# A change to a kernel

A Trainium2 kernel in raw Bass. Each change is traced through the code before it is run; then its result is given, and at the end why.

## The inputs

From the reference program:

~~~python
D_MODEL = 1024
BATCH = 1
SEQ = 512
DEPTH = 1
GRID_W = 64
CTX_LEN = 256
GLA_HEADS = 4
GLA_DK = 64
GLA_DV = 128
GLA_KEY = GLA_HEADS * GLA_DK
GLA_VAL = GLA_HEADS * GLA_DV
GLA_RANK = 16
GLA_CHUNK = 64
GATE_NORMALIZER = 16.0
POOL_WINDOWS = (2, 4, 8, 16)
POOL_GROUPS = 4
POOL_CH = 128
POOL_WIDTH = POOL_GROUPS * POOL_CH
N_BRANCHES = 2
N_EXPERTS = 16
D_EXPERT = 1024
EC_CAPACITY = 2
EPS = 1e-6
CTX_COLS = (GLA_KEY, GLA_VAL, GLA_RANK, GLA_RANK)
N_CTX_COLS = GLA_KEY + GLA_VAL + 2 * GLA_RANK
ALL_COLS = (N_CTX_COLS, GLA_KEY, GLA_VAL, POOL_WIDTH, N_BRANCHES * D_MODEL)
D_IN = N_CTX_COLS + GLA_KEY + GLA_VAL + POOL_WIDTH + N_BRANCHES * D_MODEL
DEPTH_2 = 2
HEAD_DIM = 64
ROPE_THETA = 10000.0
NORM_EPS = 1e-6
QUERY_BLOCK = 128
N_MEM = 256
SWA_HEADS = 8
SWA_KV_HEADS = 2
SWA_WINDOW = 128
NSA_HEADS = 8
NSA_KV_GROUPS = 2
NSA_CMP_BLOCK = 32
NSA_CMP_STRIDE = 16
NSA_SEL_BLOCK = 64
NSA_N_SEL = 16
NSA_WINDOW = 512
NSA_FORCE_BONUS = 1e4
MLA_HEADS = 8
N_BRANCH = 3
def setup_inputs(seed=0):
    out = dict(first_inputs(seed))
    for name, value in second_inputs(seed + 1).items():
        if name != "x":
            out[name + "_2"] = value
    return out
def setup_inputs(seed=0):
    import zlib
    import numpy as np
    out = dict(_drawn_inputs(seed))
    spreads = {}
    factors = {'ctx': 2.72,
     'c_ctx': 3.761,
     'norm1_g': 6.382,
     'norm2_g': 7.023,
     'b_decay': 6.935,
     'gla_norm_g': 8.0,
     'swa_sinks_2': 5.187,
     'nsa_pe_k_2': 8.0,
     'nsa_pe_v_2': 2.712,
     'mla_q_norm_2': 4.65,
     'mla_kv_norm_2': 2.802,
     'norm_xattn_2': 3.425}
    for name, (base, spread) in spreads.items():
        noise = np.random.default_rng([zlib.crc32(name.encode()), seed]).standard_normal(out[name].shape)
        drawn = base * np.exp(spread * noise) if base else spread * noise
        out[name] = jnp.asarray(drawn.astype(out[name].dtype))
    for name, factor in factors.items():
        out[name] = (out[name] * factor).astype(out[name].dtype)
    return out
~~~

## The kernel

This version passes the check below. Parts that the changes do not touch are left out, as marked.

~~~python
from contextlib import ExitStack
import concourse.bass as bass
from concourse import mybir
import numpy as np
F32 = mybir.dt.float32
I32 = mybir.dt.int32
U32 = mybir.dt.uint32
ALU = mybir.AluOpType
ACT = mybir.ActivationFunctionType
AX = mybir.AxisListType
P = 128
T, D, CTX, MEM = 512, 1024, 256, 256
KD, TT = D // P, T // P
DKH, DV, CHUNK = 64, 128, 64
WINDOWS = (2, 4, 8, 16)
ROWS, COLS = T // 64, 64
E, CAP, FE = 16, 2 * T // 16, 1024
LAYERS = 2
HEADS, HD = 8, 64
NCMP = (T - 32) // 16 + 1
FF = 2816
NFF = FF // P
MLA_D, MLA_R, MLA_C = 96, 384, 256
# ... lines 24 to 35 left out
def numbered(stages):
    first, n = {}, 0
    for name, count in stages:
        first[name] = n
# ... lines 40 to 46 left out
LAY, N_LAY = numbered([
    ("rms_mix", 1), ("a_fm", 10), ("v", 4), ("ot0", 4), ("merge0", 16),
    ("kcvc", 2), ("b_fm", 12), ("cmp", 4), ("ot1", 4), ("merge1", 16),
    ("kr", 2), ("lat", 5), ("rms_q", 1), ("rms_kv", 1), ("q_fm", 16), ("k_fm", 8), ("v_mla", 4),
    ("ot2", 4), ("merge2", 16), ("out", 8),
    ("rms_x", 1), ("rms_m", 1), ("xq", 4), ("xk", 4), ("xv", 2), ("ot3", 4), ("xo", 8),
# ... lines 53 to 58 stand in the diff
        if j + 1 < n:
            order.append(("raw", j + 1))
        order.append(("perm", j))
    return order
def columns(parts):
    at, n = {}, 0
    for name, width in parts:
        at[name] = (n, width)
        n += width
# ... lines 68 to 77 left out
def constants():
# ... lines 79 to 87 left out
    perm = np.zeros((P, P), np.float32)
# ... lines 89 to 91 left out
    perm = np.zeros((P, P), np.float32)
# ... lines 93 to 124 left out
def two_blocks(nc, stream, xT_d, ctxT_d, memT_d, pos_d, cst_d, cs1_d, cse_d, inv_d, pr1_d, pr2_d, out_d):
    ctx = ExitStack()
    with ctx:
# ... lines 128 to 141 left out
        bank = ctx.enter_context(nc.psum_tensor("bank", [P, 8, 512], F32))
# ... lines 143 to 145 left out
        def carve(n, dims=None, **sizes):
            a = arena[:, where[0]:where[0] + n]
            where[0] += n
            assert where[0] <= ARENA, where[0]
            return a.rearrange(dims, **sizes) if dims else a
# ... lines 151 to 201 left out
        cosT, sinT, cosM, sinM = [carve(T) for _ in range(4)]
        pr2 = carve(N_PR2)
        Q = carve(4096, "p (m t) -> p m t", m=8)
        K = carve(4096, "p (m t) -> p m t", m=8)
        V = carve(2048)
        vtok = V[:, 0:TT * 408].rearrange("p (m n) -> p m n", m=TT)
        vmla = V.rearrange("p (m n) -> p m n", m=TT)
        lat = carve(3072, "p (m t) -> p m t", m=6)
# ... lines 210 to 216 stand in the diff
        cmpb = carve(32 * NCMP, "p (j c) -> p j c", j=32)
        cmp1 = carve(4 * 32, "p (b n) -> p b n", b=4)
        vcmp = carve(P)
        small = carve(6 * 8, "p (a n) -> p a n", a=6)
        nmax, nbias, den, esink, rden, coef = [small[:, i, :] for i in range(6)]
        nsink = carve(8)
        act_ff = arena[:, N_PR2 + 4 * T:N_PR2 + 4 * T + NFF * T].rearrange("p (f t) -> p f t", f=NFF)
        hm = y[:, 0:4, :].rearrange("p k t -> p (k t)").rearrange("p (k t) -> p k t", k=KD)
        mem = lat[:, 0:4, :].rearrange("p k t -> p (k t)").rearrange("p (k t) -> p k t", k=KD)
        def c_(name):
            o, w = CST[name]
            return cst[:, o:o + w]
# ... lines 229 to 246 left out
        made2, taken2 = sem("made2"), sem("taken2")
        c2_zero, c2_ready = sem("c2_zero"), sem("c2_ready")
        squared, summed = sem("squared"), sem("summed")
        rstd_made = sem("rstd_made")
        h_made = sem("h_made")
# ... lines 252 to 274 left out
        x_made = sem("x_made")
        ang_made, sin_made = sem("ang_made"), sem("sin_made")
        layer_done = sem("layer_done")
        scored, biased, exped, cmp_masked = sem("scored"), sem("biased"), sem("exped"), sem("cmp_masked")
        turned, turned_out, pv_made, o_taken = sem("turned"), sem("turned_out"), sem("pv_made"), sem("o_taken")
# ... lines 280 to 286 left out
        class Numbers:
            def __init__(self, first, made_sem, taken_sem, base):
                self.first, self.made_sem, self.taken_sem, self.base = first, made_sem, taken_sem, base
            def no(self, name, t=0):
                return self.first[name] + t
            def bank(self, n):
                return bank[:, BANK0 + n % BANKS, :]
            def wait_made(self, eng, n):
                eng.wait_ge(self.made_sem, self.base + n + 1)
            def wait_taken(self, eng, n):
                eng.wait_ge(self.taken_sem, self.base + n + 1)
        def units():
            out = []
            for qt in range(TT):
                for hh in range(HEADS):
                    g, t = hh // 4, hh % 4
# ... lines 303 to 309 stand in the diff
                for branch in range(3):
# ... lines 311 to 317 stand in the diff
                                     v=[vcmp[0:NCMP, :]], vc=64 * g)
                        else:
                            u.update(q=Q[r, 4 + t, P * qt:P * qt + P], k=K[r, branch - 1, 0:P * (qt + 1)],
                                     nk=P * (qt + 1), kind="causal", vc=64 * g,
                                     v=[vtok[:, j, P * branch:P * branch + P] for j in range(qt + 1)])
                        out.append(u)
# ... lines 324 to 337 stand in the diff
                u["n"] = i
                u["nb"] = -(-u["nk"] // P)
                u["w"] = 128 if u["sec"] == 3 else 64
            return out
        UNITS = units()
        N_UNITS = len(UNITS)
        SECTION = [[u for u in UNITS if u["sec"] == s] for s in range(4)]
        N_CMPU = sum(u["kind"] == "cmp" for u in UNITS)
        cmp_no = {u["n"]: i for i, u in enumerate(u for u in UNITS if u["kind"] == "cmp")}
# ... lines 347 to 359 left out
        def _(pe):
# ... lines 361 to 397 left out
                    pe.drain().then_inc(slot_read, n)
            def begin(n):
# ... lines 400 to 408 stand in the diff
            def gemm_tok(n0, lhs, count, nk, width):
                quads = [W[0].tile(4) for _ in range(nk)]
                for m in range(count):
                    b = begin(n0 + m)
                    for k in range(nk):
                        ins = mm(b[:, 0:width], lhs(k, m), quads[k][:, 0:width], k == 0, k == nk - 1)
                    ins.then_inc(N[0].made_sem, 1)
                release()
            def rms_sum(n, sq0, nk, width=T):
                b = begin(n)
                for k in range(nk):
                    pe.wait_ge(squared, sq0 + k + 1)
# ... lines 421 to 436 left out
            for i in range(3):
                N[0].wait_taken(pe, n1("ada", i))
                b = begin(n1("adaT", i))
                for q in range(4):
                    ins = pe.transpose(b[:, P * q:P * q + P], adar[:, i, P * q:P * q + P], c_("ident"))
                ins.then_inc(made1, 1)
            rms_sum(n1("rms_x"), 0, KD)
# ... lines 444 to 452 stand in the diff
                    b = begin(n + i)
                    for k in range(KD):
# ... lines 455 to 460 left out
            gemm(n1("q", 0), xh, KD)
# ... lines 462 to 536 left out
            for hh in range(4):
                b = begin(n1("rms_o", hh))
                pe.wait_ge(o_squared, hh + 1)
                mm(b, c_("ones"), osq[:, hh, :], True, True).then_inc(made1, 1)
# ... lines 541 to 554 left out
            pe.wait_ge(h_made, 3 * KD)
# ... lines 556 to 629 left out
            with pe.Fori(0, LAYERS) as l:
                W[0] = Weights(l * (SLOTS_LAYER // RING) + (SLOTS_ONE + E * SLOTS_EXPERT) // RING)
                N[0] = Numbers(LAY, made2, taken2, l * N_LAY)
# ... lines 633 to 642 stand in the diff
                            mm(b[0:m, :], c_(perm)[0:m, 0:m], raw(j)[0:m], True, True).then_inc(made2, 1)
# ... lines 644 to 650 stand in the diff
                            if s >= 3:
                                pe.wait_ge(exped, ub + n - 2)
                            mm(bank[:, n % 3, 0:u["nk"]], u["q"], u["k"], True, True).then_inc(scored, 1)
                        if 2 <= s <= len(us) + 1:
                            u = us[s - 2]
                            n = u["n"]
                            pe.wait_ge(exped, ub + n + 1)
                            if u["kind"] == "cmp":
                                pe.wait_ge(cmp_masked, l * N_CMPU + cmp_no[n] + 1)
                            if s - 2 >= 2:
                                pe.wait_ge(turned_out, ub + n - 1)
                            for b in range(u["nb"]):
                                w = min(P, u["nk"] - P * b)
# ... lines 664 to 682 stand in the diff
                            b = bank[:, 7, :]
                            pe.wait_ge(tok_done, l * 16 + 4 * sec + qt + 1)
                            for k in range(4):
                                ins = pe.transpose(b[:, P * k:P * k + P], otok[:, qt % 2, P * k:P * k + P], c_("ident"))
                            ins.then_inc(made2, 1)
                    N[0].wait_taken(pe, no(f"ot{sec}", 3))
                def merge(b_no):
# ... lines 690 to 698 stand in the diff
                merge(0)
                gemm(no("kcvc", 0), xh, KD)
                gemm(no("kcvc", 1), xh, KD)
                rope("b_fm", 6, xh, KD, "perm", lambda j: (Q[:, j, :] if j < 4 else K[:, j - 4, :]))
                for i in range(2):
                    b = begin(no("cmp", i))
                    pe.wait_ge(blocks_made, l * 2 + i + 1)
                    for j in range(32):
                        ins = mm(b[:, 0:NCMP], W[0].tile(), cmpb[:, j, :], j == 0, j == 31)
# ... lines 708 to 711 left out
                mm(b[:, 0:NCMP], p2("w2k"), cmp1[:, 0, 0:NCMP], True, True).then_inc(made2, 1)
                b = begin(no("cmp", 3))
                mm(b[0:NCMP, 0:P], cmp1[:, 1, 0:NCMP], p2("w2v"), True, True).then_inc(made2, 1)
                N[0].wait_taken(pe, no("cmp", 3))
# ... lines 716 to 720 left out
                mm(b, c_("permM"), lat[:, 5, :], True, True).then_inc(made2, 1)
# ... lines 722 to 726 left out
                rope("q_fm", 8, lambda k: lat[:, k, :], 3, "permM", lambda j: Q[:, j, :])
                for j in range(8):
                    gemm(no("k_fm", j), lambda k: lat[:, 3 + k, :], 2)
# ... lines 730 to 733 left out
                N[0].wait_taken(pe, no("merge2", 15))
                for t in range(8):
# ... lines 736 to 744 stand in the diff
                N[0].wait_taken(pe, no("xv", 1))
                attend(3)
# ... lines 747 to 755 stand in the diff
                    gemm(no("down", t), lambda k: act_ff[:, k, :], NFF)
                W[0].finish(TILES_LAYER, SLOTS_LAYER)
# ... lines 758 to 763 stand in the diff
            pe.drain().then_inc(made1, 1)
        @block.scalar
        def _(act):
# ... lines 767 to 774 left out
            def squares(src, nk, base, width=T, ready=None):
                for k in range(nk):
                    if ready is not None:
                        ready(k)
                    n = base + k
                    if not (isinstance(n, int) and n < 2):
                        act.wait_ge(summed, n - 1)
                    act.activation(sq[:, k % 2, 0:width], src(k), ACT.Square).then_inc(squared, 1)
            def inv_root(N, n, slot_, features, width=T):
                N.wait_made(act, n)
                act.activation(rstd[:, slot_, 0:width], N.bank(n)[:, 0:width], ACT.Ln, bias=c_("eps"),
                               scale=1.0 / features).then_inc(N.taken_sem, 1)
# ... lines 787 to 798 left out
            for d in range(4):
# ... lines 800 to 804 left out
                act.activation(las[:, 1, :], las[:, 1, :], ACT.Ln, bias=1.0).then_inc(la_log, 1)
# ... lines 806 to 814 left out
                act.activation(kd, las[:, 2, :], ACT.Exp, scale=-s).then_inc(expo_out, 1)
# ... lines 816 to 822 left out
            for hh in range(4):
# ... lines 824 to 830 left out
                act.activation(rstd[:, hh % 2, :], rstd[:, hh % 2, :], ACT.Exp, scale=-0.5).then_inc(rstd_o, 1)
# ... lines 832 to 842 left out
            squares(lambda k: x[:, k, :], KD, 2 * KD, ready=lambda k: N.wait_taken(act, n1("out", k)))
# ... lines 844 to 854 left out
            squares(lambda k: x[:, k, :], KD, 3 * KD, ready=lambda k: N.wait_taken(act, n1("scatter", k)))
            inv_root(N, n1("rms_f"), 0, D)
            for i, (s_, c_t) in enumerate(((sinT, cosT), (sinM, cosM))):
                act.wait_ge(ang_made, i + 1)
                act.activation(c_t, s_, ACT.Sin, scale=0.5)
                act.activation(s_, s_, ACT.Sin).then_inc(sin_made, 1)
            with act.Fori(0, LAYERS) as l:
                N = Numbers(LAY, made2, taken2, l * N_LAY)
                no = N.no
                ub = l * N_UNITS
# ... lines 865 to 871 stand in the diff
                            act.wait_ge(biased, ub + n + 1)
                            if s >= 3:
                                act.wait_ge(turned, ub + n - 2)
                            if u["sink"] is not None:
# ... lines 876 to 902 stand in the diff
                attend(0)
                gates(N, "merge0", 8, ACT.Sigmoid, 0)
                N.wait_taken(act, no("b_fm", 11))
                for i in range(2):
                    N.wait_made(act, no("cmp", i))
                    act.activation(cmp1[:, i, 0:NCMP], N.bank(no("cmp", i))[:, 0:NCMP], ACT.Silu
                                   ).then_inc(taken2, 1)
# ... lines 910 to 912 left out
                squares(lambda k: lat[:, k, :], 3, sq0 + 8, ready=lambda k: N.wait_taken(act, no("lat", k)))
                for k in range(2):
                    N.wait_taken(act, no("lat", 3 + k))
                    act.wait_ge(summed, sq0 + 11)
# ... lines 917 to 922 left out
                for k in range(KD):
                    N.wait_taken(act, no("out", k))
                    act.wait_ge(summed, sq0 + 13 + k - (1 if k >= 2 else min(k, 1)) if k >= 2 else sq0 + 13)
                    act.activation(sq[:, k % 2, :], x[:, k, :], ACT.Square).then_inc(squared, 1)
                act.wait_ge(loaded_mem, l * 16 + 16)
                squares(lambda k: mem[:, k, :], KD, sq0 + 21, MEM)
                inv_root(N, no("rms_x"), 0, D)
                inv_root(N, no("rms_m"), 1, D, MEM)
                attend(3)
# ... lines 932 to 939 stand in the diff
            act.activation(rstd[:, 0, :], rstd[:, 0, :], ACT.Exp, scale=-0.5).then_inc(rstd_made, 1)
            for k in range(KD):
# ... lines 942 to 945 left out
        def _(pool):
# ... lines 947 to 950 left out
            for g, w in enumerate(WINDOWS):
# ... lines 952 to 956 left out
                while s < w:
                    dst = pa[at][:, 0:640].rearrange("p (r c) -> p r c", r=ROWS)
# ... lines 959 to 974 left out
                while s < w:
                    dst = base[at]
# ... lines 977 to 986 left out
        def _(dve):
# ... lines 988 to 990 left out
            def take(N, n, out, src=None, m=P, width=512):
                N.wait_made(dve, n)
                dve.tensor_copy(out, N.bank(n)[0:m, 0:width] if src is None else src).then_inc(N.taken_sem, 1)
# ... lines 994 to 1009 left out
            for i in range(3):
                n = n1("adaT", i)
                N.wait_made(dve, n)
                dve.tensor_tensor(mods[:, 16 * i:16 * i + 16, :].rearrange("p (j q) c -> p j q c", j=4),
                                  N.bank(n).rearrange("p (q j r) -> p j q r", q=4, j=4)[:, :, :, 0:2],
                                  p1("ada_b")[:, 16 * i:16 * i + 16].rearrange("p (j q c) -> p j q c", j=4, c=1)
                                  .to_broadcast([P, 4, 4, 2]), ALU.add).then_inc(taken1, 1)
# ... lines 1017 to 1049 left out
            for d in range(4):
# ... lines 1051 to 1074 left out
                mid, last = (31, 63) if d < 2 else (32, 0)
# ... lines 1076 to 1125 left out
            def merge(N, name, t, i, first, gate_no):
# ... lines 1127 to 1134 left out
                else:
                    dve.tensor_tensor(tmp[:, :], half, N.bank(n), ALU.mult)
                    dr()
                    dve.tensor_tensor(y[:, t, :], y[:, t, :], tmp[:, :], ALU.add).then_inc(N.taken_sem, 2)
# ... lines 1139 to 1141 left out
            for t in range(8):
                n = n1("out", t)
                N.wait_made(dve, n)
                dve.scalar_tensor_tensor(out=x[:, t, :], in0=N.bank(n), scalar=mods[:, 16 + t, 0:1], in1=x[:, t, :],
                                         op0=ALU.mult, op1=ALU.add).then_inc(taken1, 1)
# ... lines 1147 to 1222 left out
            for t in range(8):
                n = n1("scatter", t)
                N.wait_made(dve, n)
                dve.scalar_tensor_tensor(out=x[:, t, :], in0=N.bank(n), scalar=mods[:, 40 + t, 0:1], in1=x[:, t, :],
                                         op0=ALU.mult, op1=ALU.add).then_inc(taken1, 1)
# ... lines 1228 to 1239 left out
            for i, (s_, c_t, f, sg_) in enumerate(((sinT, cosT, "freq", "sign"), (sinM, cosM, "freqM", "signM"))):
# ... lines 1241 to 1251 left out
                dve.tensor_scalar(s_, s_, c_(sg_), None, ALU.mult)
                dve.tensor_tensor(c_t, c_t, c_t, ALU.mult)
                dr()
                dve.tensor_scalar(c_t, c_t, -2.0, 1.0, ALU.mult, ALU.add)
                dr()
            with dve.Fori(0, LAYERS) as l:
                N = Numbers(LAY, made2, taken2, l * N_LAY)
# ... lines 1259 to 1272 stand in the diff
                        else:
                            dve.tensor_tensor(rope2, N.bank(n), sin_, ALU.mult)
                            dr()
# ... lines 1276 to 1342 stand in the diff
                dve.wait_ge(loaded_pr2, l * 16 + 16)
                dve.tensor_scalar(nsink, p2("sinks"), -1.0, None, ALU.mult)
# ... lines 1345 to 1351 stand in the diff
                dve.wait_ge(sgate_made, l + 1)
                attend(0)
# ... lines 1354 to 1356 left out
                take(N, no("kcvc", 0), K[:, 2, :])
                take(N, no("kcvc", 1), K[:, 3, :])
                dr()
                def blocks(i, name):
                    src = K[:, 2 + i, :]
                    win = bass.AP(tensor=src.tensor, offset=src.offset, ap=[list(src.ap[0]), [1, 32], [16, NCMP]])
                    dve.tensor_tensor(cmpb, win, p2(name).rearrange("p (j o) -> p j o", o=1)
# ... lines 1364 to 1370 stand in the diff
                take(N, no("cmp", 3), vcmp[0:NCMP, :], m=NCMP, width=P)
                attend(1)
# ... lines 1373 to 1375 left out
                take(N, n, lat[:, 5, :])
                dr()
                dve.tensor_tensor(rope1[:, 0, :], lat[:, 5, :], cosM, ALU.mult)
                N.wait_made(dve, no("kr", 1))
                dve.tensor_tensor(rope2, N.bank(no("kr", 1)), sinM, ALU.mult)
                dr()
                dve.tensor_tensor(lat[:, 5, :], rope1[:, 0, :], rope2, ALU.add).then_inc(taken2, 1)
                for j in range(5):
                    take(N, no("lat", j), lat[:, j, :])
                for j in range(8):
                    dve.tensor_copy(K[64:96, j, :], lat[64:96, 5, :])
                dve.wait_ge(rstd_made, rs + 3)
# ... lines 1388 to 1394 stand in the diff
                    take(N, no("v_mla", m), vmla[:, m, :])
# ... lines 1396 to 1412 stand in the diff
                    take(N, no("xv", m), vmla[:, m, :])
                attend(3)
                residual("xo")
                dve.wait_ge(rstd_made, rs + 6)
                norm(lambda k: x[:, k, :], lambda k: h[:, k, :], lambda k: p2("norm_ffn", k), 0, KD, inc=h_made)
                for f in range(NFF):
                    n = no("gu", 2 * f + 1)
# ... lines 1420 to 1427 stand in the diff
H_ONE, H_LAYER = 3 * KD, 4 * KD
R_ONE, R_LAYER = 4, 6
# ... lines 1430 to 1510 left out
        for hh in range(HEADS):
            fm(w["mla_w_q_b_2"][l], MLA_D * hh, 3, MLA_D)
        for hh in range(HEADS):
# ... lines 1514 to 1584 left out
~~~

## The check

Each version is built for the chip and then run in the instruction-level simulator with its race detector on. The run must end, and the outputs must be finite and agree with the reference within bounds. A version can fail by a data race, a semaphore race, a deadlock, NaN or inf, wrong values, a read of memory that it has not written, or a refusal by the build. The simulator fills memory that was never written with NaN and refuses most reads of bytes that still belong to an earlier tile.

## Change 1, to the kernel above

~~~diff
--- before.py
+++ after.py
@@ -53,6 +53,7 @@
     ("rms_f", 1), ("gu", 2 * NFF), ("down", 8)])
 BANKS = 3
 BANK0 = 5
+LAST_DOWN = max(t for t in range(8) if (LAY["down"] + t) % BANKS == 0)
 def rope_order(n):
     order = [("raw", 0)]
     for j in range(n):
@@ -210,7 +211,7 @@
         OT = carve(2048, "p (m t) -> p m t", m=4)
         otok = carve(1024, "p (b n) -> p b n", b=2)
         probs = carve(3 * T, "p (b n) -> p b n", b=3)
-        probsT = carve(2 * T, "p (b n) -> p b n", b=2)
+        probsT = carve(3 * T, "p (b n) -> p b n", b=3)
         rope1 = carve(2 * T, "p (b n) -> p b n", b=2)
         rope2 = carve(T)
         sgate = carve(TT * 24, "p (m n) -> p m n", m=TT)
@@ -303,7 +304,7 @@
                     r = slice(64 * g, 64 * g + 64)
                     k0 = max(0, qt - 1)
                     out.append(dict(sec=0, qt=qt, h=hh, q=Q[r, t, P * qt:P * qt + P], k=K[r, 0, P * k0:P * (qt + 1)],
-                                    nk=P * (qt + 1 - k0), scale=1.0, kind="window",
+                                    nk=P * (qt + 1 - k0), kind="window",
                                     v=[vtok[:, j, 0:P] for j in range(k0, qt + 1)], vc=64 * g, sink=hh,
                                     gate=None, first=True, col=64 * hh, last=hh == HEADS - 1))
             for qt in range(TT):
@@ -311,7 +312,7 @@
                     for hh in range(HEADS):
                         g, t = hh // 4, hh % 4
                         r = slice(64 * g, 64 * g + 64)
-                        u = dict(sec=1, qt=qt, h=hh, scale=1.0, sink=None, gate=(qt, 3 * hh + branch),
+                        u = dict(sec=1, qt=qt, h=hh, sink=None, gate=(qt, 3 * hh + branch),
                                  first=branch == 0, col=64 * hh, last=branch == 2 and hh == HEADS - 1)
                         if branch == 0:
                             u.update(q=Q[r, t, P * qt:P * qt + P], k=cmp1[r, 2, 0:NCMP], nk=NCMP, kind="cmp",
@@ -324,14 +325,14 @@
             for qt in range(TT):
                 for hh in range(HEADS):
                     out.append(dict(sec=2, qt=qt, h=hh, q=Q[0:MLA_D, hh, P * qt:P * qt + P],
-                                    k=K[0:MLA_D, hh, 0:P * (qt + 1)], nk=P * (qt + 1), scale=MLA_D ** -0.5,
+                                    k=K[0:MLA_D, hh, 0:P * (qt + 1)], nk=P * (qt + 1),
                                     kind="causal", v=[vmla[:, j, P * (hh // 2):P * (hh // 2) + P] for j in range(qt + 1)],
                                     vc=64 * (hh % 2),
                                     sink=None, gate=None, first=True, col=64 * hh, last=hh == HEADS - 1))
             for qt in range(TT):
                 for hh in range(4):
                     out.append(dict(sec=3, qt=qt, h=hh, q=Q[:, hh, P * qt:P * qt + P], k=K[:, hh, 0:MEM], nk=MEM,
-                                    scale=P ** -0.5, kind="full",
+                                    kind="full",
                                     v=[vmla[:, j, P * hh:P * hh + P] for j in range(2)], vc=0,
                                     sink=None, gate=None, first=True, col=P * hh, last=hh == 3))
             for i, u in enumerate(out):
@@ -400,9 +401,11 @@
                 if n >= BANKS:
                     N[0].wait_taken(pe, n - BANKS)
                 return N[0].bank(n)
-            def gemm(n, rhs, nk, width=T, m=P):
+            def gemm(n, rhs, nk, width=T, m=P, normed=None):
                 b = begin(n)
                 for k in range(nk):
+                    if normed is not None:
+                        pe.wait_ge(h_made, normed + k + 1)
                     ins = mm(b[0:m, 0:width], W[0].tile(), rhs(k), k == 0, k == nk - 1)
                 ins.then_inc(N[0].made_sem, 1)
                 release()
@@ -444,9 +447,9 @@
             rms_sum(n1("rms_c"), KD, KD, CTX)
             xh = lambda k: h[:, k, :]
             ch = lambda k: hc[:, k, :]
+            for g in range(4):
+                gemm(n1("pool", g), xh, KD, normed=0 if g == 0 else None)
             pe.wait_ge(h_made, 2 * KD)
-            for g in range(4):
-                gemm(n1("pool", g), xh, KD)
             def gemm2(n):
                 ws = [W[0].tile() for _ in range(KD)]
                 for i, (src, w) in enumerate(((xh, T), (ch, CTX))):
@@ -633,10 +636,10 @@
                 no = N[0].no
                 ub = l * N_UNITS
                 sq0 = l * SQ_LAYER + SQ_ONE
-                def rope(name, n_tiles, rhs, nk, perm, raw, m=P):
+                def rope(name, n_tiles, rhs, nk, perm, raw, m=P, normed=None):
                     for i, (what, j) in enumerate(rope_order(n_tiles)):
                         if what == "raw":
-                            gemm(no(name, i), rhs, nk)
+                            gemm(no(name, i), rhs, nk, normed=normed if i == 0 else None)
                         else:
                             b = begin(no(name, i))
                             N[0].wait_taken(pe, no(name, rope_order(n_tiles).index(("raw", j))))
@@ -644,7 +647,7 @@
                 def attend(sec):
                     us = SECTION[sec]
                     first = us[0]["n"]
-                    for s in range(len(us) + 4):
+                    for s in range(len(us) + 5):
                         if s < len(us):
                             u = us[s]
                             n = u["n"]
@@ -664,19 +667,19 @@
                                 ins = pe.transpose(bank[0:w, 3 + n % 2, P * b:P * b + P],
                                                    probs[:, n % 3, P * b:P * b + w], c_("ident"))
                             ins.then_inc(turned, 1)
-                        if 3 <= s <= len(us) + 2:
-                            u = us[s - 3]
+                        if 4 <= s <= len(us) + 3:
+                            u = us[s - 4]
                             n = u["n"]
                             pe.wait_ge(turned_out, ub + n + 1)
-                            if s - 3 >= 2:
+                            if s - 4 >= 2:
                                 pe.wait_ge(o_taken, ub + n - 1)
                             for b in range(u["nb"]):
                                 w = min(P, u["nk"] - P * b)
                                 ins = mm(bank[:, 5 + n % 2, 0:P],
-                                         probsT[0:w, n % 2, P * b:P * b + P], u["v"][b], b == 0, b == u["nb"] - 1)
+                                         probsT[0:w, n % 3, P * b:P * b + P], u["v"][b], b == 0, b == u["nb"] - 1)
                             ins.then_inc(pv_made, 1)
-                        if s >= 4 and us[s - 4]["last"]:
-                            qt = us[s - 4]["qt"]
+                        if s >= 5 and us[s - 5]["last"]:
+                            qt = us[s - 5]["qt"]
                             n = no(f"ot{sec}", qt)
                             if qt >= 1:
                                 N[0].wait_taken(pe, n - 1)
@@ -690,9 +693,10 @@
                     for t in range(8):
                         gemm(no(f"merge{b_no}", 2 * t), xh, KD)
                         gemm(no(f"merge{b_no}", 2 * t + 1), lambda k: OT[:, k, :], 4)
+                pe.wait_ge(x_made, l * KD + LAST_DOWN + 1)
                 rms_sum(no("rms_mix"), sq0, KD)
-                pe.wait_ge(h_made, l * H_LAYER + H_ONE + KD)
-                rope("a_fm", 5, xh, KD, "perm", lambda j: (Q[:, j, :] if j < 4 else K[:, 0, :]))
+                hb = l * H_LAYER + H_ONE
+                rope("a_fm", 5, xh, KD, "perm", lambda j: (Q[:, j, :] if j < 4 else K[:, 0, :]), normed=hb)
                 gemm_tok(no("v"), lambda k, m: h[:, k, P * m:P * m + P], TT, KD, 408)
                 N[0].wait_taken(pe, no("v", 3))
                 attend(0)
@@ -736,9 +740,9 @@
                     gemm(no("out", t), lambda k: y[:, k, :], KD)
                 rms_sum(no("rms_x"), sq0 + 13, KD)
                 rms_sum(no("rms_m"), sq0 + 21, KD, MEM)
-                pe.wait_ge(h_made, l * H_LAYER + H_ONE + 3 * KD)
                 for j in range(4):
-                    gemm(no("xq", j), xh, KD)
+                    gemm(no("xq", j), xh, KD, normed=hb + KD if j == 0 else None)
+                pe.wait_ge(h_made, hb + 3 * KD)
                 for j in range(4):
                     gemm(no("xk", j), lambda k: hm[:, k, :], KD, MEM)
                 gemm_tok(no("xv"), lambda k, m: hm[:, k, P * m:P * m + P], 2, KD, 512)
@@ -747,9 +751,8 @@
                 for t in range(8):
                     gemm(no("xo", t), lambda k: OT[:, k, :], 4)
                 rms_sum(no("rms_f"), sq0 + 29, KD)
-                pe.wait_ge(h_made, l * H_LAYER + H_ONE + 4 * KD)
                 for f in range(NFF):
-                    gemm(no("gu", 2 * f), xh, KD)
+                    gemm(no("gu", 2 * f), xh, KD, normed=hb + 3 * KD if f == 0 else None)
                     gemm(no("gu", 2 * f + 1), xh, KD)
                 N[0].wait_taken(pe, no("gu", 2 * NFF - 1))
                 for t in range(8):
@@ -758,6 +761,7 @@
             rms_sum_final = Numbers({"rms_final": 0}, made1, taken1, N_ONE)
             N[0] = rms_sum_final
             b = bank[:, BANK0, :]
+            pe.wait_ge(x_made, LAYERS * KD + LAST_DOWN + 1)
             for k in range(KD):
                 pe.wait_ge(squared, SQ_ONE + LAYERS * SQ_LAYER + k + 1)
                 mm(b, c_("ones"), sq[:, k % 2, :], k == 0, k == KD - 1).then_inc(summed, 1)
@@ -865,7 +869,7 @@
                 sq0 = l * SQ_LAYER + SQ_ONE
                 def attend(sec):
                     us = SECTION[sec]
-                    for s in range(len(us) + 4):
+                    for s in range(len(us) + 5):
                         if s < len(us):
                             u = us[s]
                             n = u["n"]
@@ -876,27 +880,27 @@
                                 act.activation(esink[:, n % 8:n % 8 + 1], p2("sinks", u["sink"]), ACT.Exp,
                                                bias=nbias[:, n % 8:n % 8 + 1])
                             act.activation(probs[:, n % 3, 0:u["nk"]], bank[:, n % 3, 0:u["nk"]], ACT.Exp,
-                                           bias=nbias[:, n % 8:n % 8 + 1], scale=u["scale"],
+                                           bias=nbias[:, n % 8:n % 8 + 1],
                                            accum_out=den[:, n % 8:n % 8 + 1]).then_inc(exped, 1)
                         if 2 <= s <= len(us) + 1:
                             u = us[s - 2]
                             n = u["n"]
                             act.wait_ge(turned, ub + n + 1)
-                            if s - 2 >= 2:
-                                act.wait_ge(pv_made, ub + n - 1)
+                            if s - 2 >= 3:
+                                act.wait_ge(pv_made, ub + n - 2)
                             w = min(P, u["nk"])
-                            act.activation(probsT[0:w, n % 2, 0:P * u["nb"]], bank[0:w, 3 + n % 2, 0:P * u["nb"]],
+                            act.activation(probsT[0:w, n % 3, 0:P * u["nb"]], bank[0:w, 3 + n % 2, 0:P * u["nb"]],
                                            ACT.Copy).then_inc(turned_out, 1)
-                        if s >= 4 and us[s - 4]["last"]:
-                            qt = us[s - 4]["qt"]
+                        if s >= 5 and us[s - 5]["last"]:
+                            qt = us[s - 5]["qt"]
                             n = no(f"ot{sec}", qt)
                             N.wait_made(act, n)
                             act.activation(OT[:, :, P * qt:P * qt + P],
                                            bank[:, 7, :].rearrange("p (k t) -> p k t", k=4), ACT.Copy
                                            ).then_inc(taken2, 1)
-                act.wait_ge(x_made, l * KD + KD)
+                act.wait_ge(x_made, l * KD + 1)
                 act.dma_start(pr2, pr2_d[bass.ds(l, 1)].rearrange("a p n -> p (a n)")).then_inc(loaded_pr2, 16)
-                squares(lambda k: x[:, k, :], KD, sq0)
+                squares(lambda k: x[:, k, :], KD, sq0, ready=lambda k: act.wait_ge(x_made, l * KD + k + 1))
                 inv_root(N, no("rms_mix"), 0, D)
                 N.wait_taken(act, no("v", 3))
                 act.activation(sgate, vtok[:, :, 384:408], ACT.Sigmoid).then_inc(sgate_made, 1)
@@ -932,8 +936,8 @@
                 squares(lambda k: x[:, k, :], KD, sq0 + 29, ready=lambda k: N.wait_taken(act, no("xo", k)))
                 inv_root(N, no("rms_f"), 0, D)
                 gates(N, "gu", NFF, ACT.Silu, 0)
-            act.wait_ge(x_made, LAYERS * KD + KD)
-            squares(lambda k: x[:, k, :], KD, SQ_ONE + LAYERS * SQ_LAYER)
+            squares(lambda k: x[:, k, :], KD, SQ_ONE + LAYERS * SQ_LAYER,
+                    ready=lambda k: act.wait_ge(x_made, LAYERS * KD + k + 1))
             act.wait_ge(made1, N_ONE + 1)
             act.activation(rstd[:, 0, :], bank[:, BANK0, :], ACT.Ln, bias=c_("eps"), scale=1.0 / D)
             act.drain()
@@ -1259,14 +1263,14 @@
                 no = N.no
                 ub = l * N_UNITS
                 rs = l * R_LAYER + R_ONE
-                def rope(name, n_tiles, raw, out, cos_, sin_, scaled=0):
+                def rope(name, n_tiles, raw, out, cos_, sin_, scaled, factor):
                     order = rope_order(n_tiles)
                     for i, (what, j) in enumerate(order):
                         n = no(name, i)
                         dr()
                         N.wait_made(dve, n)
                         if what == "raw":
-                            dve.tensor_scalar(raw(j), N.bank(n), HD ** -0.5 if j < scaled else 1.0, None, ALU.mult
+                            dve.tensor_scalar(raw(j), N.bank(n), factor if j < scaled else 1.0, None, ALU.mult
                                               ).then_inc(taken2, 1)
                             dr()
                             dve.tensor_tensor(rope1[:, j % 2, :], raw(j), cos_, ALU.mult)
@@ -1276,67 +1280,76 @@
                             dve.tensor_tensor(out(j), rope1[:, j % 2, :], rope2, ALU.add).then_inc(taken2, 1)
                 def attend(sec):
                     us = SECTION[sec]
-                    for s in range(len(us) + 3):
-                        if s < len(us):
-                            u = us[s]
-                            n, nk, c8 = u["n"], u["nk"], slice(u["n"] % 8, u["n"] % 8 + 1)
+                    c8 = lambda u: slice(u["n"] % 8, u["n"] % 8 + 1)
+                    for s in range(len(us) + 4):
+                        now = us[s] if s < len(us) else None
+                        if now:
+                            n, nk = now["n"], now["nk"]
                             S = bank[:, n % 3, :]
-                            dve.wait_ge(scored, ub + n + 1)
-                            if u["kind"] in ("causal", "window"):
+                            if now["kind"] != "full":
+                                dve.wait_ge(scored, ub + n + 1)
+                            if now["kind"] in ("causal", "window"):
                                 dve.tensor_tensor(S[:, nk - P:nk], S[:, nk - P:nk], c_("causal"), ALU.add)
-                                if u["kind"] == "window" and nk > P:
+                                if now["kind"] == "window" and nk > P:
                                     dve.tensor_tensor(S[:, 0:P], S[:, 0:P], c_("recent"), ALU.add)
-                                dr()
-                            if u["kind"] == "cmp":
-                                o = NCMP * u["qt"]
+                            if now["kind"] == "cmp":
+                                o = NCMP * now["qt"]
                                 dve.tensor_tensor(S[:, 0:nk], S[:, 0:nk], c_("cmp_add")[:, o:o + NCMP], ALU.add)
-                                dr()
-                            if u["scale"] == 1.0 and u["sink"] is None:
-                                dve.tensor_reduce(nbias[:, c8], S[:, 0:nk], AX.X, ALU.max, negate=True
+                        two = us[s - 2] if 2 <= s <= len(us) + 1 else None
+                        if two:
+                            d8 = c8(two)
+                            if two["sink"] is not None or two["kind"] == "cmp":
+                                dve.wait_ge(exped, ub + two["n"] + 1)
+                            if two["sink"] is not None:
+                                dve.tensor_tensor(den[:, d8], den[:, d8], esink[:, d8], ALU.add)
+                            if two["kind"] == "cmp":
+                                dve.tensor_scalar(den[:, d8], den[:, d8], 1e-30, None, ALU.max)
+                        dr()
+                        if now:
+                            if now["kind"] == "full":
+                                dve.wait_ge(scored, ub + n + 1)
+                            if now["sink"] is None:
+                                dve.tensor_reduce(nbias[:, c8(now)], S[:, 0:nk], AX.X, ALU.max, negate=True
                                                   ).then_inc(biased, 1)
                             else:
-                                dve.tensor_reduce(nmax[:, c8], S[:, 0:nk], AX.X, ALU.max, negate=True)
+                                dve.tensor_reduce(nmax[:, c8(now)], S[:, 0:nk], AX.X, ALU.max, negate=True)
                                 dr()
-                            if u["sink"] is not None:
-                                dve.tensor_tensor(nbias[:, c8], nmax[:, c8], nsink[:, u["sink"]:u["sink"] + 1],
-                                                  ALU.min).then_inc(biased, 1)
-                            elif u["scale"] != 1.0:
-                                dve.tensor_scalar(nbias[:, c8], nmax[:, c8], u["scale"], None, ALU.mult
-                                                  ).then_inc(biased, 1)
-                            if u["kind"] == "cmp":
-                                dve.wait_ge(exped, ub + n + 1)
-                                dve.scalar_tensor_tensor(out=probs[:, n % 3, 0:nk], in0=probs[:, n % 3, 0:nk], scalar=1.0,
-                                                         in1=c_("cmp_mul")[:, o:o + NCMP], op0=ALU.mult, op1=ALU.mult)
-                                dr().then_inc(cmp_masked, 1)
-                                dve.tensor_reduce(den[:, c8], probs[:, n % 3, 0:nk], AX.X, ALU.add)
-                        if s >= 3:
+                                dve.tensor_tensor(nbias[:, c8(now)], nmax[:, c8(now)],
+                                                  nsink[:, now["sink"]:now["sink"] + 1], ALU.min).then_inc(biased, 1)
+                        if two:
+                            if two["sink"] is None and two["kind"] != "cmp":
+                                dve.wait_ge(exped, ub + two["n"] + 1)
+                            dve.reciprocal(rden[:, d8], den[:, d8])
+                        if 3 <= s <= len(us) + 2 and us[s - 3]["gate"] is not None and not us[s - 3]["first"]:
                             u = us[s - 3]
-                            n, c8 = u["n"], slice(u["n"] % 8, u["n"] % 8 + 1)
+                            dve.tensor_tensor(coef[:, c8(u)], rden[:, c8(u)],
+                                              sgate[:, u["gate"][0], u["gate"][1]:u["gate"][1] + 1], ALU.mult)
+                        if 1 <= s <= len(us) and us[s - 1]["kind"] == "cmp":
+                            u = us[s - 1]
+                            n, w, o = u["n"], u["nk"], NCMP * u["qt"]
+                            dve.wait_ge(exped, ub + n + 1)
+                            dve.tensor_tensor(probs[:, n % 3, 0:w], probs[:, n % 3, 0:w], c_("cmp_mul")[:, o:o + NCMP],
+                                              ALU.mult)
+                            dr().then_inc(cmp_masked, 1)
+                            dve.tensor_reduce(den[:, c8(u)], probs[:, n % 3, 0:w], AX.X, ALU.add)
+                            dr()
+                        if s >= 4:
+                            u = us[s - 4]
+                            n = u["n"]
                             O = bank[:, 5 + n % 2, u["vc"]:u["vc"] + u["w"]]
                             dst = otok[:, u["qt"] % 2, u["col"]:u["col"] + u["w"]]
                             dve.wait_ge(pv_made, ub + n + 1)
-                            if u["sink"] is not None:
-                                dve.tensor_tensor(den[:, c8], den[:, c8], esink[:, c8], ALU.add)
-                                dr()
-                            if u["kind"] == "cmp":
-                                dve.tensor_scalar(den[:, c8], den[:, c8], 1e-30, None, ALU.max)
-                                dr()
-                            dve.reciprocal(rden[:, c8], den[:, c8])
-                            dr()
                             if u["first"] and u["h"] == 0 and u["qt"] >= 2:
                                 N.wait_made(dve, no(f"ot{sec}", u["qt"] - 2))
                             if u["gate"] is None:
-                                ins = dve.tensor_scalar(dst, O, rden[:, c8], None, ALU.mult)
+                                ins = dve.tensor_scalar(dst, O, rden[:, c8(u)], None, ALU.mult)
+                            elif u["first"]:
+                                ins = dve.tensor_scalar(dst, O, rden[:, c8(u)],
+                                                        sgate[:, u["gate"][0], u["gate"][1]:u["gate"][1] + 1],
+                                                        ALU.mult, ALU.mult)
                             else:
-                                qt_, gc = u["gate"]
-                                gate = sgate[:, qt_, gc:gc + 1]
-                                if u["first"]:
-                                    ins = dve.tensor_scalar(dst, O, rden[:, c8], gate, ALU.mult, ALU.mult)
-                                else:
-                                    dve.tensor_tensor(coef[:, c8], rden[:, c8], gate, ALU.mult)
-                                    dr()
-                                    ins = dve.scalar_tensor_tensor(out=dst, in0=O, scalar=coef[:, c8], in1=dst,
-                                                                   op0=ALU.mult, op1=ALU.add)
+                                ins = dve.scalar_tensor_tensor(out=dst, in0=O, scalar=coef[:, c8(u)], in1=dst,
+                                                               op0=ALU.mult, op1=ALU.add)
                             ins.then_inc(o_taken, 1)
                             if u["last"]:
                                 dr().then_inc(tok_done, 1)
@@ -1345,7 +1358,7 @@
                 dve.wait_ge(rstd_made, rs + 1)
                 norm(lambda k: x[:, k, :], lambda k: h[:, k, :], lambda k: p2("norm_mix", k), 0, KD, inc=h_made)
                 rope("a_fm", 5, lambda j: (Q[:, j, :] if j < 4 else K[:, 0, :]),
-                     lambda j: (Q[:, j, :] if j < 4 else K[:, 0, :]), cosT, sinT, scaled=4)
+                     lambda j: (Q[:, j, :] if j < 4 else K[:, 0, :]), cosT, sinT, 4, HD ** -0.5)
                 for m in range(TT):
                     take(N, no("v", m), vtok[:, m, :], width=408)
                 dr()
@@ -1364,7 +1377,7 @@
                                       .to_broadcast([P, 32, NCMP]), ALU.add).then_inc(blocks_made, 1)
                 blocks(0, "pek")
                 rope("b_fm", 6, lambda j: (Q[:, j, :] if j < 4 else K[:, j - 4, :]),
-                     lambda j: (Q[:, 4 + j, :] if j < 4 else K[:, j - 4, :]), cosT, sinT, scaled=4)
+                     lambda j: (Q[:, 4 + j, :] if j < 4 else K[:, j - 4, :]), cosT, sinT, 4, HD ** -0.5)
                 N.wait_made(dve, no("cmp", 0))
                 blocks(1, "pev")
                 take(N, no("cmp", 2), cmp1[:, 2, 0:NCMP], width=NCMP)
@@ -1388,7 +1401,8 @@
                 norm(lambda k: lat[:, k, :], lambda k: lat[:, k, :], lambda k: p2("qn", k), 0, 3)
                 norm(lambda k: lat[:, 3 + k, :], lambda k: lat[:, 3 + k, :], lambda k: p2("kvn", k), 1, 2)
                 dr().then_inc(lat_normed, 1)
-                rope("q_fm", 8, lambda j: Q[:, j, :], lambda j: Q[:, j, :], cosM, sinM)
+                rope("q_fm", 8, lambda j: Q[:, j, :], lambda j: Q[:, j, :], cosM, sinM,
+                     8, MLA_D ** -0.5)
                 for j in range(8):
                     take(N, no("k_fm", j), K[0:64, j, :], m=64)
                 for m in range(TT):
@@ -1396,17 +1410,20 @@
                 attend(2)
                 for t in range(8):
                     merge(N, "merge2", t, 2 * t, False, g0 + 16 + t + 1)
-                def residual(name):
+                def residual(name, tell=False):
                     for t in range(8):
                         n = no(name, t)
                         N.wait_made(dve, n)
                         dve.tensor_tensor(x[:, t, :], N.bank(n), x[:, t, :], ALU.add).then_inc(taken2, 1)
+                        if tell:
+                            dr().then_inc(x_made, 1)
                 residual("out")
                 dve.wait_ge(rstd_made, rs + 5)
                 norm(lambda k: x[:, k, :], lambda k: h[:, k, :], lambda k: p2("norm_x", k), 0, KD, inc=h_made)
                 norm(lambda k: mem[:, k, :], lambda k: hm[:, k, :], lambda k: p2("norm_mem", k), 1, KD, MEM, inc=h_made)
                 for j in range(4):
-                    take(N, no("xq", j), Q[:, j, :])
+                    N.wait_made(dve, no("xq", j))
+                    dve.tensor_scalar(Q[:, j, :], N.bank(no("xq", j)), P ** -0.5, None, ALU.mult).then_inc(taken2, 1)
                 for j in range(4):
                     take(N, no("xk", j), K[:, j, 0:MEM], width=MEM)
                 for m in range(2):
@@ -1420,8 +1437,7 @@
                     N.wait_made(dve, n)
                     dve.wait_ge(gates_made, g0 + 24 + f + 1)
                     dve.tensor_tensor(act_ff[:, f, :], sig[:, f % 2, :], N.bank(n), ALU.mult).then_inc(taken2, 2)
-                residual("down")
-                dr().then_inc(x_made, KD)
+                residual("down", tell=True)
             dve.wait_ge(rstd_made, R_ONE + LAYERS * R_LAYER + 1)
             norm(lambda k: x[:, k, :], lambda k: h[:, k, :], lambda k: gfinal[:, k:k + 1], 0, KD, inc=out_ready)
 SQ_ONE, SQ_LAYER = 4 * KD, 37
~~~

### Trace

1. The hunks in order.
- New `LAST_DOWN`; `probsT` grows from 2 to 3 slots.
- `scale` leaves the units; sections 2 and 3 scale Q instead (`MLA_D ** -0.5` in `rope`, `P ** -0.5` on `xq`).
- `gemm` and PE `rope` gain `normed`, a per-k wait on `h_made`; used by `pool`, `a_fm`, `xq`, `gu`.
- PE `attend`: PV at s−4 on `probsT` slot `n % 3` (banks 5, 6); `ot` at s−5 (bank 7).
- PE waits `x_made` before `rms_mix` and the final sum (bank 5).
- ACT `attend`: slot `n % 3`, `pv_made` wait relaxed, OT copy at s−5.
- ACT: `pr2` DMA after `x_made ≥ l*KD+1`; squares wait per k.
- DVE `attend` restaged: `den`, `rden`, `coef`, `nbias`, `probs`, `otok`, fewer drains.
- `residual("down")` raises `x_made` by 1 per tile.

2. LAY by hand: merge0 19–34, kcvc 35, b_fm 37, cmp 49, ot1 53, merge1 57, kr 73, lat 75, rms_q 80, q_fm 82, k_fm 98, v_mla 106, ot2 110, merge2 114, out 130, rms_x 138, xq 140, xk 144, xv 148, ot3 150, xo 154, rms_f 162, gu 163–206, down 207–214. 207 % 3 = 0, so t = 0, 3, 6 use bank 5 and `LAST_DOWN` = 6.

3. Does `rms_mix` (n = 0, bank 5, `begin` waits nothing) overwrite a `down` result? The removed increment of KD per layer and the old wait `l*KD+KD` give `x_made` = 8 on entry to the loop. Layer 0 tile t raises it to 9+t. PE at l=1 waits 8+6+1 = 15, the drain after tile 6 was read. At l=0 it waits 7, below 8; whether the first block raises 8 at once is left out. `a_fm` 0 (bank 6) and 1 (bank 7, last used by down 5 and earlier) come after `h_made`, which DVE raises after its down 7 read. Final sum: 16+7 = 23; layer 1 tile t gives 17+t, so t=6. Closed. ACT square k waits `l*8+k+1`: at l=1, k=0 that is 9, tile 0. Matches.

4. Earlier `pr2` DMA: is `pr2` still read? `pr2` is carved at 4T with length N_PR2 if the carve starts at 0, and `act_ff` starts at `N_PR2 + 4*T`, directly behind it, so PE's remaining `down` reads of `act_ff` lie outside. DVE's last `p2` read is `norm_ffn`, before the drain that raises `x_made` to 9. ACT's `sinks` read and PE's `w2k`/`w2v` reads precede waits that `down` depends on. Closed.

5. `normed` counts. `a_fm`: hb+1..hb+8. `xq`: hb+9..hb+16, raised by `norm_x`; `xk` waits hb+24 for `hm`. `gu`: hb+25..hb+32; H_LAYER = 32 agrees. `pool`: 1..8, which needs `h` normed before `hc`; those lines and `norm` are left out. `norm` writes `h` only after `rstd_made`, which follows PE work later than the earlier readers of `h`.

6. `probsT` slots. ACT writes slot n%3 after `pv_made ≥ ub+n-2`, the PV of unit n−3, same slot. PE reads after `turned_out ≥ ub+n+1`. For the first three units of a section the previous PVs are done, as PE ended with `wait_taken` of `ot` 3. Transpose bank `3+n%2` keeps its `turned_out` wait.

7. Cycles? PE step s needs exp(s−3), exp(s−2), copy(s−4), `o_taken` of s−6; for cmp, `cmp_masked` of s−2, which DVE raises at its step s−1 after `scored`(s−1), exp(s−2), exp(s−3). ACT step s: `biased`(s), `turned`(s−3) from PE step s−1, `turned`(s−2) from PE step s, `pv_made`(s−5) from PE step s−1. DVE step s: `scored`(s), exp(s−2), exp(s−1), `pv_made`(s−4) from PE step s. PE step s needs only DVE steps up to s−1 and ACT steps up to s−2. `tok_done` for u comes at DVE step u+4, used at PE step u+5; the ACT copy is at its step u+5, and PE step u+5 needs nothing later. No cycle. Ranges: DVE's last s = len+3 handles unit len−1; PE and ACT reach len+4 for `ot`.

8. Bank 7 and banks 5/6 keep their guards: `o_taken ≥ ub+n-1` frees bank `5+n%2` from unit n−2. Score bank n%3: PE waits exp(n−3), which followed DVE's reduce through `biased`.

9. Same-engine reads on DVE. The Trainium skill, "VectorE: DVE Perf Modes", states that a read after a write on DVE needs a semaphore or equivalent, and that a `[P,1]` scalar is read stale otherwise. Each step has one unconditional `dr()`.
- Mask add, then `dr()`, then reduce: ordered.
- `den` adjust for `two`, `dr()`, reciprocal: ordered.
- `rden`(u) written at step u+2; `coef` reads it at u+3, output at u+4, each past a `dr()`.
- `coef`(u) written at u+3, read at u+4 after that step's `dr()`.
- cmp: `den` reduce at u+1 followed by `dr()`, max at u+2.
- `dst` accumulate: the same columns come 8 units apart, with drains between.
- Columns `n % 8`: lifetime at most 5 steps. ACT's `accum_out` to `den`(n) follows `biased`(n), whose reduce follows drains after the reciprocal of n−8.

10. `den` and `esink` from ACT: every read of `den`(two) stands behind `exped ≥ ub+n+1` in one of the two branches. `esink` is written by the activation before the one that increments `exped`, an arrangement formerly reached through `pv_made`; ScalarE's queue is strict FIFO by the skill's PSUM page, and the wait is on the later instruction. The cmp `probs` multiply waits `exped` and PE waits `cmp_masked`, raised by a drain. The `den` reduce then reads `probs` beside PE's transpose, both reads; ACT rewrites that slot after `biased`(n+3), past the following `dr()`. `cmp_masked` order is unit order.

11. `otok` slot reuse at qt ≥ 2 keeps `wait_made` of `ot` qt−2. `nsink` and `sgate` reads are unchanged in source.

12. Values. Section 2: raw Q is multiplied by 96^−0.5 before both rope terms; `perm` acts on the scaled raw, so the result is linear. All 8 tiles are scaled; K is not. The causal mask is no longer scaled, so it only masks harder. Section 3 scales Q by 128^−0.5. `nbias` is −max of scaled scores, as Exp with scale 1 needs. The `xq` op has one PSUM input, fp32: legal.

13. Space: `probsT` adds 512 floats, 2 KiB per partition. `ARENA` is left out, so the assert cannot be evaluated. `act_ff` spans 11264 floats: Q, K, V and 1024 of `lat`, untouched by the shift.

14. No fault follows from the printed lines. The riskiest new access is the `rms_mix` write to bank 5 while DVE still adds `down` tiles; `pe.wait_ge(x_made, l * KD + LAST_DOWN + 1)` closes it. Open points are the arena size and the norm order in the first block. The version is expected to pass.

Verdict before the run: it passes the check (chance of passing: 72 in 100).

### Result

The version passed the check.

## Why change 1 passed

A near version failed with a data race:

~~~text
PsumBankConflict: PSUM bank conflict (core 0): PE WRITE(bank) and the earlier DVE READ(bank) both use PSUM bank 5, partitions 0-31, and nothing orders them: the earlier instruction is DVE instruction #1606 and engine PE is only synchronized with DVE instructions through #1604.
Prior Instruction I-12871 : DVE TensorTensor wait:S[made2]>=R[DVE_tmp_12868] out=[dt.float32@x_set+3072:[[4096, 128], [1, 512]]] in=[dt.float32@bank_set+2560:[[4096, 128], [1, 512]], dt.float32@x_set+3072:[[4096, 128], [1, 512]]] op=AluOpType.add  update:S[taken2]++1
[cut]
~~~

From that version to this one:

~~~diff
--- before.py
+++ after.py
@@ -54,4 +54,5 @@
 BANKS = 3
 BANK0 = 5
+LAST_DOWN = max(t for t in range(8) if (LAY["down"] + t) % BANKS == 0)
 def rope_order(n):
     order = [("raw", 0)]
@@ -693,4 +694,5 @@
                         gemm(no(f"merge{b_no}", 2 * t), xh, KD)
                         gemm(no(f"merge{b_no}", 2 * t + 1), lambda k: OT[:, k, :], 4)
+                pe.wait_ge(x_made, l * KD + LAST_DOWN + 1)
                 rms_sum(no("rms_mix"), sq0, KD)
                 hb = l * H_LAYER + H_ONE
@@ -760,4 +762,5 @@
             N[0] = rms_sum_final
             b = bank[:, BANK0, :]
+            pe.wait_ge(x_made, LAYERS * KD + LAST_DOWN + 1)
             for k in range(KD):
                 pe.wait_ge(squared, SQ_ONE + LAYERS * SQ_LAYER + k + 1)
~~~

The most fragile place is bank 5 at the layer boundary. `rms_mix` is number 0 of `LAY`, so `begin` skips `wait_taken` and returns bank 5. `down` starts at 207, so tiles 0, 3 and 6 also land in bank 5. Before the change, ACT's `act.wait_ge(x_made, l * KD + KD)` held every square, and through `squared` every `rms_mix` matmul, until DVE had read all eight `down` tiles. With per-k waits the first square needs only tile 0, and PE's last `begin`, for `down` tile 7, waits only for the read of tile 4, so nothing orders the first matmul after the read of tile 6.

`pe.wait_ge(x_made, l * KD + LAST_DOWN + 1)` restores the order: at l = 1 it waits for 15, raised by `dr().then_inc(x_made, 1)` after DVE read tile 6. The wait for 23 does the same before the final sum.

The near version lacked both waits. Its message shows `I-12871`, a DVE add reading `bank_set+2560` (5 × 512, bank 5) and `x_set+3072` (6 × 512, tile 6): the `residual("down")` line at t = 6, since tile 6 of `out` (136) and of `xo` (160) lands in bank 6. The PE write is cut from the message. The next PE write to bank 5 after `down` tile 6 is the `rms_mix` sum after layer 0 and the final sum after layer 1, the two places that the added waits stand before.

The rule comes from the message and from the Trainium skill, "PSUM — Partial Sum Buffer": two engines on one bank and quadrant must be ordered by a semaphore, or the chip raises a collision error and reads go wrong. Behaviour on a chip: not run.

The trace in hindsight. Steps 2 and 3 decided it: `down` at 207, `LAST_DOWN` = 6, waits of 15 and 23, and the near version's message shows the same read, `down` tile 6 in bank 5. Step 3 rested on the left-out first-block increment of `x_made`, step 4 on a guess that the carve starts at 0, step 5 on the left-out `norm` and its order, step 13 on the unprinted `ARENA`. The pass settles the arena size and, in the simulator, the `h`-before-`hc` order, the l = 0 wait and the earlier `pr2` DMA. Step 10's order for `esink` was accepted by the race detector only; on a chip, not run.

To carry over. When a wait for a whole group of tiles is split into per-tile waits, list what the old wait also ordered through other engines, here the reuse of PSUM bank 5 by a stage whose `begin` waits for nothing. Then check that the next writer of that bank waits for the last tile read out of it.
